# A change to a kernel

A Trainium2 kernel in raw Bass. Each change is traced through the code before it is run; then its result is given, and at the end why.

## The inputs

From the reference program:

~~~python
D_MODEL = 1024
BATCH = 1
SEQ = 128
DEPTH = 2
DEC_BATCH = 1
DEC_SEQ = 1024
PAST_LEN = 128
GRID_W = 64
N_MIXERS = 2
N_HYENA = (DEPTH + 1) // 2
N_SSD = DEPTH // 2
RMS_EPS = 1e-6
HY_SHORT_W = 3
HY_EMB = 33
HY_BANDS = (HY_EMB - 1) // 2
HY_HIDDEN = 64
HY_SHORT_DECAY_FRAC = 0.3
HY_LONG_DECAY_FRAC = 1.5
HY_DECAY_TARGET = 1e-2
HY_MAX_DECAY = math.log(HY_DECAY_TARGET) / HY_SHORT_DECAY_FRAC
HY_MIN_DECAY = math.log(HY_DECAY_TARGET) / HY_LONG_DECAY_FRAC
SSD_D_INNER = 2 * D_MODEL
SSD_HEAD_DIM = 64
SSD_HEADS = SSD_D_INNER // SSD_HEAD_DIM
SSD_GROUPS = 4
SSD_STATE = 128
SSD_CONV_W = 5
SSD_CHUNK = 128
SSD_XBC = SSD_D_INNER + 2 * SSD_GROUPS * SSD_STATE
SSD_IN = SSD_D_INNER + SSD_XBC + 2 * SSD_HEADS
N_EXPERTS = 16
EXPERT_FF = 1024
EC_FACTOR = 2
kernel_name = 'hybrid_hyena_ssd_expert_choice_dit_step'
~~~

The reference program's inputs, by name, type and shape:

~~~text
x_prompt: float32 [1, 128, 1024]
x_sample: float32 [1, 1024, 1024]
state_ssd: float32 [1, 1, 2, 32, 64, 128]
c: float32 [1, 1024]
c_ctx: float32 [1024]
norm_g: float32 [2, 2, 1024]
ada_w: float32 [2, 1024, 6144]
ada_b: float32 [2, 6144]
hy_in_w: float32 [1, 1024, 3072]
hy_in_b: float32 [1, 3072]
hy_short_w: float32 [1, 3, 3072]
hy_short_b: float32 [1, 3072]
hy_f_w1: float32 [1, 33, 64]
hy_f_b1: float32 [1, 64]
hy_f_w2: float32 [1, 64, 64]
hy_f_b2: float32 [1, 64]
hy_f_w3: float32 [1, 64, 2048]
hy_f_freq: float32 [1, 64]
hy_f_bias: float32 [1, 1024]
hy_out_w: float32 [1, 1024, 1024]
ssd_in_w: float32 [1, 1024, 5184]
ssd_conv_w: float32 [1, 5, 3072]
ssd_conv_b: float32 [1, 3072]
ssd_dt_bias: float32 [1, 2, 32]
ssd_A_log: float32 [1, 2, 32]
ssd_D: float32 [1, 32]
ssd_norm_g: float32 [1, 2048]
ssd_out_w: float32 [1, 2048, 1024]
moe_router: float32 [2, 1024, 16]
moe_w_gate: float32 [2, 16, 1024, 1024]
moe_w_up: float32 [2, 16, 1024, 1024]
moe_w_down: float32 [2, 16, 1024, 1024]
final_norm_g: float32 [1024]
~~~

## The kernel

This version passes the check below. Parts that the changes do not touch are left out, as marked.

~~~python
from contextlib import ExitStack
import numpy as np
import concourse.bass as bass
from concourse import mybir
F32 = mybir.dt.float32
F32R = mybir.dt.float32r
U32 = mybir.dt.uint32
ALU = mybir.AluOpType
ACT = mybir.ActivationFunctionType
AX = mybir.AxisListType
P = 128
D = 1024
KD = D // P
TILES = 9
CTX_ROWS = 128
LAT = 1024
TOK = CTX_ROWS + LAT
CTX, LATENT = 0, 1
EPS = 1e-6
HALF = 512
# ... lines 21 to 23 left out
HEADS = 32
# ... lines 25 to 31 left out
CAP_CTX = 2 * CTX_ROWS // EXPERTS
SLOTS = CAP_LAT + CAP_CTX
GAPPED = TOK + 2
# ... lines 35 to 44 stand in the diff
def third(h, k, piece):
    return h[:, k, piece * THIRD:(piece + 1) * THIRD]
class Chain:
    def __init__(self, eng, sem, base=0):
        self.eng, self.sem, self.base, self.n = eng, sem, base, 0
    def step(self, ins):
        ins.then_inc(self.sem, 1)
        self.n += 1
        return self.base + self.n
    def link(self, ins):
        self.eng.wait_ge(self.sem, self.step(ins))
class Mem:
    def __init__(self, nc, ctx, prefix=""):
        self.nc, self.ctx, self.prefix, self.sems = nc, ctx, prefix, []
        ctx.callback(self.clear)
# ... lines 60 to 62 left out
    def sb(self, name, shape, dt=F32):
        return self.ctx.enter_context(self.nc.sbuf_tensor(self.prefix + name, shape, dt))
    def psum(self, name="banks"):
        return self.ctx.enter_context(self.nc.psum_tensor(self.prefix + name, [P, 8, HALF], F32))
    def sem(self, name):
        sem = self.nc.alloc_semaphore(name=self.prefix + name)
        self.sems.append(sem)
        return sem
ADA_SLOTS = 4
ADA_K = KD // ADA_SLOTS
FRONT_PIECES = 4
F_ROW = 16
COND_PAD = 32
class Modulation:
# ... lines 77 to 95 stand in the diff
        eng.wait_ge(self.s_acc, ADA_SLOTS * (n + 1))
def row_blocks(a):
    return a.rearrange("(n j w) -> j n w", j=4, w=P)
def phase_front(nc, io, keep):
    mod = keep["modulation"]
    rows = mod.rows
    with ExitStack() as ctx:
        m = Mem(nc, ctx, "front_")
        RING = 3
# ... lines 105 to 107 left out
        filt = keep["filter_net"]
        filt.weights(m)
        HF = 3
        w, split = keep["hy_w"], keep["hy_split"]
        s_wh, s_wl = keep["s_hy_lead"], keep["s_hy_rest"]
# ... lines 113 to 116 left out
        hf = m.sb("h", [P, HF, KD, P])
        st = m.sb("stats", [P, 2, 3])
        pb = keep["first_banks"]
# ... lines 120 to 127 left out
        s_dve = m.sem("dve")
# ... lines 129 to 140 left out
        s_ea = m.sem("evicted_act")
        s_ed = m.sem("evicted_dve")
        s_hi = m.sem("leading_ready")
# ... lines 144 to 152 stand in the diff
        with nc.Block() as block:
            @block.sync
            def _(sp):
                sp.dma_start(cond_rows[0:8, :], io["c_ctx"].rearrange("(k p) -> k p", p=P)).then_inc(s_c, 16)
                sp.dma_start(cond_rows[8:16, :], io["c"][0].rearrange("(k p) -> k p", p=P)).then_inc(s_c, 16)
# ... lines 158 to 164 stand in the diff
                        sp.wait_ge(s_xn, t - RING + 1)
                    sp.dma_start(xr[:, b, :], src(t)).then_inc(s_x[b], 16)
                    if t:
# ... lines 168 to 175 stand in the diff
                for n, name in enumerate(("hy_f_b1", "hy_f_b2", "hy_f_freq")):
                    for half in range(2):
# ... lines 178 to 183 left out
            def _(act):
# ... lines 185 to 197 left out
                def tile_evict(t):
                    act.wait_ge(s_xt, t + 1)
                    if t == 0:
# ... lines 201 to 215 stand in the diff
                for c in range(2):
                    act.activation(cond_t[:, :, c], pb[:, 0, 8 * c:8 * c + 8], ACT.Silu).then_inc(s_silu, 1)
# ... lines 218 to 222 left out
                filt.sine(act, 0)
                tile_stats(0)
                for t in range(TILES + 2):
                    if t + 1 < TILES:
                        tile_stats(t + 1)
                    if 1 <= t <= TILES:
# ... lines 229 to 240 stand in the diff
                pe.wait_ge(s_silu, 2)
                mod.product(pe, 0, pb[:, PIECE_BANK[0], 0:P])
                pe.wait_ge(s_stage, 16 * (len(keep["param_rows"]) + 6))
# ... lines 244 to 251 stand in the diff
                pe.wait_ge(s_row, FRONT_PIECES)
# ... lines 253 to 270 stand in the diff
                dve.memset(cond_t[:, :, :], 0.0).then_inc(s_pad, 1)
                dve.memset(rows[:, :, :], 0.0).then_inc(s_rows0, 1)
                ch.link(dve.memset(keep["eps"][:, :], EPS))
                dve.memset(st[:, :, :], 0.0).then_inc(s_pad, 1)
                def piece(n):
                    mod.finished(dve, n)
# ... lines 277 to 290 left out
                    dve.tensor_scalar(xn[:, b, :], xr[:, t % RING, :], st[:, b, 2:3], None, ALU.mult).then_inc(s_xn, 1)
                def tile_evict(t):
# ... lines 293 to 301 stand in the diff
                    dve.tensor_tensor(h_lo[:, :, t * P:(t + 1) * P], hf[:, t % HF, :, :],
                                      h_hi[:, :, t * P:(t + 1) * P].bitcast(F32), ALU.subtract).then_inc(s_lo, 1)
                dve.wait_ge(s_bias, 64)
                piece(0)
                dve.wait_ge(s_tr, 4)
# ... lines 307 to 314 stand in the diff
                for h in range(2):
                    dve.tensor_copy(keep["d_skip"][h * HEAD:(h + 1) * HEAD, :], d_all[h * HEAD:(h + 1) * HEAD, 0, h::2])
                tile_position(1)
                dve.wait_ge(s_mt, 1)
                turned = pb[:, MOD_BANK, :].rearrange("p (n j w) -> p n j w", n=FRONT_PIECES, j=4)
                for c in range(2):
                    modulation_columns(dve, keep, 0, c, slice(0, KD), turned[:, 0:2, :, c], turned[:, 2:4, :, c], s_gain)
                dve.wait_ge(s_gain, 4)
                for t in range(TILES + 3):
# ... lines 324 to 326 left out
                        tile_scale(t)
                    if t >= 3:
# ... lines 329 to 339 stand in the diff
    if scale is not None:
        gains = keep["prm"][:, 3, layer * KD + ks.start:layer * KD + ks.stop]
        dve.scalar_tensor_tensor(keep["gain1"][:, layer, c, ks].rearrange("p (n j) -> p n j", j=4), scale, 1.0,
                                 gains.rearrange("p (n j) -> p n j", j=4), ALU.add, ALU.mult).then_inc(s_gain, 1)
def phase_norm(nc, io, keep, layer):
    x_rows = io["x_dram"].rearrange("(t p) d -> t p d", p=P)
    with ExitStack() as ctx:
        m = Mem(nc, ctx, f"norm{layer}_")
        RING = 4
# ... lines 349 to 351 left out
        hf = m.sb("h", [P, 2, KD, P])
        st = m.sb("stats", [P, 2, 3])
        pb = m.psum()
# ... lines 355 to 360 left out
        s_ea = m.sem("evicted_act")
        s_ed = m.sem("evicted_dve")
        s_hi = m.sem("leading_ready")
        s_lo = m.sem("trailing_ready")
# ... lines 365 to 368 left out
        with nc.Block() as block:
# ... lines 370 to 378 left out
            def _(act):
# ... lines 380 to 390 left out
                def tile_evict(t):
                    act.wait_ge(s_tr, t + 1)
                    if t >= 2:
                        act.wait_ge(s_lo, t - 1)
                    for k in range(0, 4):
                        gain, shift = args(t, k)
                        act.activation(hf[:, t % 2, k, :], pb[:, 2 * (t % 2) + k // 4, (k % 4) * P:(k % 4 + 1) * P],
                                       ACT.Identity, bias=shift, scale=gain).then_inc(s_ea, 1)
                def tile_lead(t):
                    act.wait_ge(s_ea, 4 * t + 4)
                    act.wait_ge(s_ed, 4 * t + 4)
                    act.activation(h_hi[:, :, t * P:(t + 1) * P], hf[:, t % 2, :, :], ACT.Copy).then_inc(s_hi, 1)
# ... lines 403 to 411 left out
            def _(pe):
                for t in range(TILES):
                    pe.wait_ge(s_xn, t + 1)
                    if t >= 2:
                        pe.wait_ge(s_ea, 4 * (t - 1))
                        pe.wait_ge(s_ed, 4 * (t - 1))
# ... lines 418 to 422 left out
            def _(dve):
# ... lines 424 to 431 left out
                def tile_evict(t):
                    dve.wait_ge(s_tr, t + 1)
                    if t >= 2:
                        dve.wait_ge(s_lo, t - 1)
                    for k in range(4, KD):
                        gain, shift = args(t, k)
                        dve.tensor_scalar(hf[:, t % 2, k, :], pb[:, 2 * (t % 2) + k // 4, (k % 4) * P:(k % 4 + 1) * P],
                                          gain, shift, ALU.mult, ALU.add).then_inc(s_ed, 1)
                def tile_rest(t):
                    dve.wait_ge(s_hi, t + 1)
                    dve.tensor_tensor(h_lo[:, :, t * P:(t + 1) * P], hf[:, t % 2, :, :],
                                      h_hi[:, :, t * P:(t + 1) * P].bitcast(F32), ALU.subtract).then_inc(s_lo, 1)
# ... lines 444 to 452 left out
def hyena_weights(sp, io, keep, q):
    win = io["hy_in_w"][0].rearrange("(k p) (s j c) -> p k s j c", p=P, s=3, c=P)
    sp.dma_start(keep["hy_w"][:, q % 3, :, :], win[:, :, HY_PARTS[q % 3], q // 3, :]).then_inc(keep["s_hy_w"][q % 3], 16)
def phase_hyena_in(nc, io, keep):
    mod = keep["modulation"]
    rows = mod.rows
    with ExitStack() as ctx:
        m = Mem(nc, ctx, "hyin_")
        w = keep["hy_w"]
        split = keep["hy_split"]
        filt = keep["filter_net"]
# ... lines 464 to 469 left out
        pb = keep["first_banks"]
        s_hi, s_lo = keep["s_hy_lead"], keep["s_hy_rest"]
        s_mm = m.sem("projected")
# ... lines 473 to 476 left out
        s_dve = m.sem("dve")
# ... lines 478 to 487 left out
        prm = keep["prm"]
# ... lines 489 to 492 left out
        def bank(q):
# ... lines 494 to 505 left out
        with nc.Block() as block:
            @block.sync
            def _(sp):
# ... lines 509 to 511 left out
                def vectors(layer):
                    at = 12 * layer
                    sp.wait_ge(s_row, 12 * (layer + 1) - FRONT_PIECES)
# ... lines 515 to 519 left out
                for q in range(HY_TILES):
                    if q + 3 < HY_TILES:
                        sp.wait_ge(s_lo, q + 1)
                        hyena_weights(sp, io, keep, q + 3)
                    if q + 1 < LAST:
                        mod.load(sp, q + 1 + FRONT_PIECES)
# ... lines 526 to 529 left out
                mod.finished(sp, 23)
# ... lines 531 to 534 left out
                sp.wait_ge(s_ur, HY_TILES)
                store_u(sp, LAST_BLOCK, keep["s_last_stored"])
            @block.tensor
# ... lines 538 to 551 stand in the diff
                        pe.transpose(turned_out(q), rows[:, 12 + n, :], keep["ident"][:, :])
                def turn(blk, gos):
                    b = blk % 2
# ... lines 555 to 563 left out
                for q in range(HY_TILES):
                    project(q)
                    turn_piece(q)
                    if q < LAST:
                        mod.product(pe, q + FRONT_PIECES, piece_out(q))
# ... lines 569 to 574 left out
            def _(act):
                def evict(q):
# ... lines 577 to 579 left out
                    else:
                        act.wait_ge(s_mm, q + 1)
# ... lines 582 to 588 left out
                    act.activation(pad[:, pd, THIRD + 3:GAPPED + 1].rearrange("p (a c) -> p a c", c=THIRD),
                                   pb[:, bank(q) + 1:bank(q) + 3, 0:THIRD], ACT.Identity, bias=bias).then_inc(s_ev, 1)
                    act.wait_ge(s_ev, q + 1)
                    act.activation(mid[:, pd, :], pad[:, pd, 1:1 + GAPPED], ACT.Identity,
                                   bias=prm[:, 2, 96 + part * 8 + blk:97 + part * 8 + blk],
                                   scale=prm[:, 2, 24 + part * 8 + blk:25 + part * 8 + blk]).then_inc(s_mid, 1)
                def lead(q):
                    act.wait_ge(keep["s_hy_w"][q % 3], 16 * (q // 3 + 1))
                    if q >= 2:
                        act.wait_ge(s_lo, q - 1)
                        act.wait_ge(s_mm, q - 1)
                    act.activation(split[:, q % 2, 0, :, :], w[:, q % 3, :, :], ACT.Copy).then_inc(s_hi, 1)
                def evict_u(blk, gos):
                    b = blk % 2
                    for go in gos:
# ... lines 604 to 607 left out
                        act.activation(u_rows[:, b, tiles[0]:tiles[1], :],
                                       pb[:, 6 + go % 2, 0:(tiles[1] - tiles[0]) * P].rearrange("p (a c) -> p a c", c=P),
                                       ACT.Copy).then_inc(s_ur, 1)
# ... lines 611 to 623 left out
            def _(dve):
                def rest(q):
                    dve.wait_ge(s_hi, q + 1)
                    dve.tensor_tensor(split[:, q % 2, 1, :, :], w[:, q % 3, :, :],
                                      split[:, q % 2, 0, :, :].bitcast(F32), ALU.subtract).then_inc(s_lo, 1)
                def piece(q):
# ... lines 630 to 632 left out
                    if turned is not None:
                        ks = slice(4 * (turned % 2), 4 * (turned % 2) + 4)
                        cols = turned_out(q).rearrange("p (n j w) -> p n j w", n=1, j=4)
                        for c in range(2):
                            modulation_columns(dve, keep, 1, c, ks, cols[:, :, :, c] if turned < 2 else None,
                                               cols[:, :, :, c] if turned >= 2 else None, s_gain)
                    dve.tensor_tensor(rows[:, n, :], piece_out(q), rows[:, n, :], ALU.add).then_inc(s_row, 1)
                def a_rows(layer):
                    if layer == 0:
                        dve.wait_ge(s_gin, 64)
                    dve.wait_ge(s_row, 12 * layer + 10 - FRONT_PIECES)
                    at = slice(12 * layer + 8, 12 * layer + 10)
                    dve.scalar_tensor_tensor(rows[:, at, :], rows[:, at, :], 1.0, rows[:, 2 * layer:2 * layer + 2, :],
                                             ALU.add, ALU.mult).then_inc(s_ar, 2)
                for b in range(2):
                    for at in (0, CTX_ROWS + 1, GAPPED + 1):
# ... lines 649 to 655 stand in the diff
                    if q < LAST:
                        piece(q)
                    for layer in range(2):
                        if q == 12 * layer + 10 - FRONT_PIECES:
                            a_rows(layer)
                    dve.wait_ge(s_mid, q + 1)
                    first = prm[:, 2, part * 8 + blk:part * 8 + blk + 1]
                    last = prm[:, 2, 48 + part * 8 + blk:49 + part * 8 + blk]
                    ch.link(dve.scalar_tensor_tensor(mid[:, pd, :], pad[:, pd, 0:GAPPED], first, mid[:, pd, :],
# ... lines 665 to 667 left out
                    dve.scalar_tensor_tensor(out[:, n, :], pad[:, pd, 2:2 + GAPPED], last, mid[:, pd, :],
# ... lines 669 to 686 left out
TAPS = 2 * LAT + 2 * CTX_ROWS
TAP_TILES = TAPS // P
FOLD = TAPS // 2
ROUND = 1.5 * 2.0 ** 23
TWO_PI_HI = 6.28125
TWO_PI_LO = float(2 * np.pi - 6.28125)
PI_IN = 3.1415925
# ... lines 694 to 711 stand in the diff
        self.w1 = m.sb("f_w1", [HY_EMB, HY_HID])
        self.w2 = m.sb("f_w2", [P, HY_HID])
    def load(self, eng):
        io, s_in = self.io, self.s_in
        eng.dma_start(self.z[:, :], io["zfeat"]).then_inc(s_in, 16)
        eng.dma_start(self.w1[:, :], io["hy_f_w1"][0]).then_inc(s_in, 16)
        for half in range(2):
            at = slice(half * HY_HID, (half + 1) * HY_HID)
            eng.dma_start(self.w2[at, :], io["hy_f_w2"][0]).then_inc(s_in, 16)
    def products(self, pe, pb, layer):
        pe.wait_ge(self.s_in, 64)
        if layer:
            pe.wait_ge(self.s_sin, 1)
        for n in range(self.PIECES):
            for half in range(2):
                at = slice(half * HY_HID, (half + 1) * HY_HID)
                cols = n * self.WIDTH
                if layer:
# ... lines 730 to 751 stand in the diff
        ch.link(dve.scalar_tensor_tensor(arg[:, :], turns[:, :], -TWO_PI_LO, arg[:, :], ALU.mult, ALU.add))
        dve.tensor_scalar(arg[:, :], arg[:, :], PI_IN, -PI_IN, ALU.min, ALU.max).then_inc(self.s_arg, 1)
# ... lines 754 to 767 left out
CONV_TILES = (("transforms", [P, FWD_SIZE]), ("window", [P, 2, HALF]), ("u", [P, TILES, HALF]),
# ... lines 769 to 774 left out
def conv_filter_half(sp, io, keep, h):
    at = slice(h * HALF, (h + 1) * HALF)
# ... lines 777 to 779 left out
    for back in range(2):
        sp.dma_start(w3[back * HY_HID:(back + 1) * HY_HID, :],
                     io["hy_f_w3"][0][:, back * D + h * HALF:back * D + (h + 1) * HALF]).then_inc(s_half, 16)
# ... lines 783 to 786 left out
def phase_long_conv(nc, io, keep):
    with ExitStack() as ctx:
        m = Mem(nc, ctx, "conv_")
        with ExitStack() as rounded:
            rates, win_r, ut_r, taps_r, z_r, kf_ctx_r = [
                rounded.enter_context(nc.sbuf_tensor("conv_rounded_" + name, shape, F32R)) for name, shape in CONV_TILES]
# ... lines 793 to 810 left out
        pb = m.psum()
# ... lines 812 to 822 left out
        s_dve = m.sem("dve")
# ... lines 824 to 834 left out
        filt = keep["filt"]
# ... lines 836 to 842 left out
        with nc.Block() as block:
            @block.sync
            def _(sp):
                for h in range(2):
# ... lines 847 to 850 left out
                    sp.dma_start(ut[:, :, :], io["u_dram"][:, :, h * HALF:(h + 1) * HALF]).then_inc(s_u, 16)
# ... lines 852 to 874 left out
            def _(pe):
# ... lines 876 to 883 left out
                def transform(order, leading, trailing, ctx_parts, ready, counter, free, h):
                    for at, blk in enumerate(order):
# ... lines 886 to 888 left out
                        for part in (RE, IM):
# ... lines 890 to 893 left out
                            else:
                                group, half = 2 + (blk - 2) // 2, blk % 2
                                own, other = (0, 1) if part == RE else (1, 0)
                                for which, table in ((own, 0), (other, 1 + part)):
                                    src = 2 * (group - 1) + which
# ... lines 899 to 1014 left out
            def _(dve):
                tt_ = dve.tensor_tensor
                with dve.Fori(0, 2) as h:
# ... lines 1018 to 1128 left out
                    for ct in range(CT_HALF):
                        v = vs[ct % 2]
                        dve.wait_ge(s_ve, h * CT_HALF + (ct + 1))
                        def piece(n, k=1):
# ... lines 1133 to 1169 left out
class Router:
    COLS = 32
    BATCHES = ((0, 5), (5, TILES))
    def __init__(self, m, io, keep, layer, pb, turn_bank, part_bank, small_bank):
        self.io, self.keep, self.layer = io, keep, layer
        self.turned = pb[:, turn_bank:turn_bank + 2, :]
        self.part = pb[:, part_bank, 0:P]
        self.logit = pb[:, small_bank, 0:EXPERTS]
        self.aff_t = pb[0:EXPERTS, small_bank, :]
        self.h_rows = io["h_dram"].rearrange("(t p) d -> t p d", p=P)
        self.hr = m.sb("h_rows", [P, 2, D])
        self.ht = m.sb("h_turned", [P, KD, P])
        self.vec = m.sb("vec", [P, 2, 2, D])
        self.wr = m.sb("router", [P, KD, self.COLS])
        self.adder = m.sb("adder", [P, EXPERTS])
        self.parts = m.sb("parts", [P, P])
        self.st = m.sb("stats", [P, 2, 3])
        self.top = m.sb("top", [P, 3, TILES])
        self.lg = m.sb("logits", [P, TILES, EXPERTS])
        self.ex = m.sb("ex", [P, TILES, EXPERTS])
        self.junk = m.sb("junk", [P, D])
        self.s_wr = m.sem("router_in")
        self.s_pad = m.sem("router_padded")
        self.s_add = m.sem("adder_ready")
        self.s_vec = m.sem("vectors_in")
        self.s_sq = m.sem("squared")
        self.s_rt = m.sem("root")
        self.s_dve = m.sem("router_dve")
        self.s_h = m.sem("h_ready")
        self.s_hs = [m.sem(f"h_stored{b}") for b in range(2)]
        self.s_tr = m.sem("h_transposed")
        self.s_ht = m.sem("ht_ready")
        self.s_pt = m.sem("partial_logits")
        self.s_pk = m.sem("parts_kept")
        self.s_lg = m.sem("logits")
        self.s_lk = m.sem("logits_kept")
        self.s_sh = m.sem("logits_less_max")
        self.s_ex = m.sem("exp_ready")
        self.s_af = m.sem("affinities")
        self.s_at = m.sem("affinity_transposed")
        self.s_ct = m.sem("affinity_kept")
    def load(self, sp):
        io, layer = self.io, self.layer
        sp.wait_ge(self.s_pad, 1)
        sp.dma_start(self.wr[:, :, 0:EXPERTS], io["moe_router"][layer].rearrange("(k p) e -> p k e", p=P)).then_inc(self.s_wr, 16)
        for c in range(2):
            for n, which in enumerate((V_A2, V_B2)):
                sp.dma_start(self.vec[:, c, n, :], io["vec_dram"][layer, c, which:which + 1, :].partition_broadcast(P)
                             ).then_inc(self.s_vec, 16)
# ... lines 1219 to 1323 left out
def phase_hyena_out(nc, io, keep):
    x_rows = io["x_dram"].rearrange("(t p) d -> t p d", p=P)
    with ExitStack() as ctx:
# ... lines 1327 to 1336 left out
        pb = m.psum()
# ... lines 1338 to 1344 left out
        s_lo = m.sem("trailing_ready")
        s_x = [m.sem(f"x_in{b}") for b in range(3)]
        s_mm = m.sem("projected")
# ... lines 1348 to 1358 left out
        with nc.Block() as block:
# ... lines 1360 to 1391 left out
            def _(act):
# ... lines 1393 to 1398 left out
                for half in range(2):
                    act.wait_ge(s_w[half], 16)
                    for piece in range(W_PIECES):
                        ks, cols = weight_piece(half, piece)
# ... lines 1403 to 1429 left out
            def _(pe):
                def project(t, half):
                    if half == 0:
                        pe.wait_ge(s_lo, lead_count(t))
                        if t >= 2:
                            pe.wait_ge(s_t, t - 1)
                    for k in range(KD):
                        if t == 0 and half and k % 2 == 0:
                            pe.wait_ge(s_lo, piece_count(1, k // 2))
                        for a, b in ((0, 0), (1, 0), (0, 1)):
                            ins = pe.matmul(pb[:, 2 * (t % 2) + half, :], g_parts[:, t % 2, a, k, :],
                                            w_parts[:, b, k, half * HALF:(half + 1) * HALF],
                                            start=(k == 0 and a + b == 0), stop=(k == KD - 1 and b == 1))
                    if half:
                        ins.then_inc(s_mm, 1)
# ... lines 1445 to 1460 left out
            def _(dve):
                ch = Chain(dve, router.s_dve)
                def rest_of_weights(half):
                    for piece in range(W_PIECES):
                        ks, cols = weight_piece(half, piece)
# ... lines 1466 to 1513 left out
PIECES = 6
def expert_piece(io, layer, j, expert):
    name, half = (("moe_w_gate", 0), ("moe_w_up", 0), ("moe_w_gate", 1), ("moe_w_up", 1),
                  ("moe_w_down", 0), ("moe_w_down", 1))[j]
    return io[name][layer].rearrange("e (k p) n -> p e k n", p=P)[:, expert, :, half * HALF:(half + 1) * HALF]
class Choice:
    def __init__(self, m, keep, pb):
        SEG = 64 + EXPERTS
        self.keep, self.pb = keep, pb
        self.vals = m.sb("vals", [SEG, CAP_LAT])
        self.idx = m.sb("idx", [SEG, CAP_LAT], U32)
        self.idxf = m.sb("idxf", [SEG, CAP_LAT])
        self.late = m.sb("late_half", [EXPERTS, 2, CAP_LAT])
        self.early = m.sb("early_wins", [EXPERTS, CAP_LAT])
        self.ctx_top = m.sb("ctx_top", [EXPERTS, 2, CAP_CTX])
        self.four = m.sb("ctx_slots_four_times", [EXPERTS, 2, 4, 32])
        self.s_top = m.sem("slots_chosen")
        self.s_it = m.sem("slots_transposed")
    def turn(self, pe):
        pb, keep, vals, idxf, four = self.pb, self.keep, self.vals, self.idxf, self.four
# ... lines 1534 to 1543 left out
        late, early, ctx_top, four = self.late, self.early, self.ctx_top, self.four
# ... lines 1545 to 1567 left out
        keep, pb = self.keep, self.pb
# ... lines 1569 to 1581 left out
        pb = m.psum()
        choice = Choice(m, keep, pb)
        s_dve = m.sem("dve")
# ... lines 1585 to 1619 left out
        pb = m.psum()
# ... lines 1621 to 1628 left out
        s_dve = m.sem("dve")
# ... lines 1630 to 1831 left out
        pb = m.psum()
        ring = keep["ring"]
# ... lines 1834 to 1843 left out
        s_wh = m.sem("down_leading")
        s_wl = m.sem("down_trailing")
# ... lines 1846 to 2003 left out
        keep["ring"] = m.sb("ring", [P, PIECES, KD, HALF])
# ... lines 2005 to 2044 left out
    at = z_tile_of(q) * P if x is None else INNER + x * P
# ... lines 2046 to 2060 left out
GH = HEADS // GROUPS
# ... lines 2062 to 2068 left out
def phase_ssd_in(nc, io, keep):
    with ExitStack() as ctx:
        m = Mem(nc, ctx, "ssdin_")
        w, wdt, hcol = keep["ssd_w"], keep["ssd_wdt"], keep["ssd_hcol"]
        split = m.sb("w_split", [P, 2, 2, KD, P], F32R)
# ... lines 2074 to 2084 left out
        pb = m.psum()
        s_w, s_wdt = keep["s_ssd_w"], keep["s_ssd_wdt"]
        s_hi = m.sem("w_leading")
        s_lo = m.sem("w_trailing")
        s_dts = m.sem("dt_weights_split")
        s_mm = m.sem("projected")
# ... lines 2091 to 2093 left out
        s_dve = m.sem("dve")
# ... lines 2095 to 2112 left out
        prm, rates, tri, ident = keep["prm"], keep["rates"], keep["tri"], keep["ident"]
# ... lines 2114 to 2149 left out
        with nc.Block() as block:
# ... lines 2151 to 2178 left out
                def load(q):
                    if q < TILES_IN:
                        sp.wait_ge(s_lo, q - SSD_RING + 1)
                        ssd_weight(sp, io, keep, q)
# ... lines 2183 to 2207 left out
            def _(pe):
                def project(q, half):
                    if half == 0:
                        pe.wait_ge(s_lo, q + 1)
                        if q >= 2:
                            pe.wait_ge(s_ev, q - 1)
                    ins = product3(pe, lambda piece: pb[:, bank(q) + piece, 0:THIRD],
                                   (split[:, q % 2, 0, :, :], split[:, q % 2, 1, :, :]), lambda w_, k: w_[:, k, :],
                                   keep["h_parts"], third, range(4 * half, 4 * half + 4))
                    if half == 1:
                        ins.then_inc(s_mm, 1)
# ... lines 2219 to 2613 left out
def phase_scan(nc, io, keep):
    x_rows = io["x_dram"].rearrange("(t p) d -> t p d", p=P)
    N = TILES * GROUPS
    RING = 3
    with ExitStack() as ctx:
# ... lines 2619 to 2637 left out
        pb = m.psum()
# ... lines 2639 to 2641 left out
        s_in = [m.sem(f"group_in{b}") for b in range(RING)]
# ... lines 2643 to 2667 left out
        rates, ident, tri, prm = keep["rates"], keep["ident"], keep["tri"], keep["prm"]
# ... lines 2669 to 2676 left out
        with nc.Block() as block:
            @block.sync
            def _(sp):
                def load(n):
                    t, g, r = n // GROUPS, n % GROUPS, n % RING
                    if n >= RING:
                        sp.wait_ge(s_zg, n - RING + 1)
                    src = bass.AP(io["row_dram"].tensor, (t * 2 * HEADS + g * GH) * P, [[0, P], [HEADS * P, 2], [1, GH * P]])
                    sp.dma_start(cum[:, r, :, :, :].rearrange("p d h l -> p d (h l)"), src).then_inc(s_cum[r], 16)
                    sp.dma_start(xbc[:, r, :, :], io["xbc_dram"][t, :, g, :, :]).then_inc(s_in[r], 16)
                    sp.dma_start(xg[:, r, :], io["xrow_dram"][t, :, g * GW:(g + 1) * GW]).then_inc(s_in[r], 16)
                    if t:
                        sp.dma_start(sg[:, r, :, :], io["s_dram"][t, :, g, :, :]).then_inc(s_in[r], 16)
                    sp.dma_start(zg[:, r, :, :], io["z_dram"][t, :, 4 * g:4 * g + 4, :]).then_inc(s_in[r], 16)
# ... lines 2691 to 2714 left out
            def _(pe):
# ... lines 2716 to 2721 left out
                def project(n):
                    t, g = n // GROUPS, n % GROUPS
                    pe.wait_ge(s_zg, n + 1)
                    if t == 0:
                        pe.wait_ge(s_gw, 4 * (g + 1))
                    if t >= 2 and g == 0:
                        pe.wait_ge(s_pe, t - 1)
                    for half in range(2):
                        for j in range(4):
                            k = 4 * g + j
                            ins = pe.matmul(pb[:, out_bank(t) + half, :], yc[:, n % RING, j, :], w[:, k, half * HALF:(half + 1) * HALF],
                                            start=(k == 0), stop=(k == Z_TILES - 1))
                    ins.then_inc(s_pj, 1)
# ... lines 2735 to 2769 left out
            def _(act):
# ... lines 2771 to 2775 left out
                def decays(n):
# ... lines 2777 to 2780 left out
                    for h in range(GH):
                        col = g * GH + h
# ... lines 2783 to 2811 left out
            def _(dve):
                def exponents(n):
# ... lines 2814 to 2817 left out
                    for h in range(GH):
                        col = HEADS + g * GH + h
# ... lines 2820 to 2945 left out
def build(nc, io):
    with ExitStack() as ctx:
        m = Mem(nc, ctx)
        tri = m.sb("tri", [P, 5, P])
        keep = {
# ... lines 2951 to 2954 left out
            "prm": m.sb("prm", [P, 4, 120]),
# ... lines 2956 to 2958 left out
            "s_const": ctx.enter_context(nc.semaphore("const_in")),
# ... lines 2960 to 2975 left out
        early = Mem(nc, hyena, "hyena_")
        with nc.sbuf_tensor("hyena_rounded_work", [P, KD * D], F32R) as rounded:
            keep["hyena_work_r"] = rounded
        keep["hyena_work"] = early.sb("work", [P, KD * D])
        keep["hyout_w"] = keep["hyena_work"][:, :].rearrange("p (k n) -> p k n", k=KD)
        keep["s_g_stored"] = early.sem("g_stored")
        keep["s_hyout_w"] = [early.sem(f"hyout_w_in{half}") for half in range(2)]
        until_conv = ctx.enter_context(ExitStack())
        early = Mem(nc, until_conv, "early_")
        keep["filt"] = early.sb("filt", [P, FOLD])
        keep["negt"] = early.sb("negt", [P, TAP_TILES])
        ring = early.sb("ring", [P, ADA_SLOTS, ADA_K, HALF])
        keep["s_last_stored"] = early.sem("last_block_stored")
        keep["s_negt"], keep["s_conv_half"] = early.sem("times_in"), early.sem("filter_half_in")
        rows8 = ring[:, :, :, :].rearrange("p a b c -> p (a b) c")
        keep["conv_early"] = (rows8[:, 0, :], rows8[:, 1, :], rows8[0:1, 3, :], rows8[:, 4:8, :])
        with ExitStack() as inner:
            early = Mem(nc, inner, "hyin_early_")
            keep["modulation"] = Modulation(io, keep, ring, early.sb("mod_rows", [P, 24, P]),
                                            [early.sem(f"ada_in{u}") for u in range(ADA_SLOTS)], early.sem("ada_summed"))
            keep["hy_w"] = early.sb("hyena_w", [P, 3, KD, P])
# ... lines 2997 to 3006 stand in the diff
            phase_hyena_in(nc, io, keep)
        phase_long_conv(nc, io, keep)
# ... lines 3009 to 3012 left out
        with ExitStack() as ssd:
            keep["rates"] = ssd.enter_context(nc.sbuf_tensor("rates", [P, TILES, 5, 2 * HEADS], F32))
            with ExitStack() as inner:
                keep["h_parts"] = [inner.enter_context(nc.sbuf_tensor(f"h1_{part}", [P, KD, TOK], F32R))
                                   for part in ("leading", "trailing")]
                early = Mem(nc, inner, "ssd_")
                keep["ssd_w"] = early.sb("w", [P, SSD_RING, KD, P])
                keep["ssd_wdt"] = early.sb("wdt", [P, KD, 2 * HEADS])
                keep["ssd_hcol"] = early.sb("head_columns", [2 * HEADS, 3])
                keep["s_ssd_w"] = [early.sem(f"w_in{b}") for b in range(SSD_RING)]
                keep["s_ssd_wdt"] = early.sem("dt_weights_in")
# ... lines 3024 to 3038 left out
        at = np.concatenate([np.arange(n), n - np.arange(n)])
        at[n] = 0
# ... lines 3041 to 3092 left out
    io = {n[3:]: nc.dram_tensor(n, a.shape, F32, kind="ExternalInput").ap() for n, a in arrays.items()}
# ... lines 3094 to 3100 left out
    arrays, io = lay_out(nc, inputs)
# ... lines 3102 to 3104 left out
~~~

## The check

Each version is built for the chip and then run in the instruction-level simulator with its race detector on. The run must end, and the outputs must be finite and agree with the reference within bounds. A version can fail by a data race, a semaphore race, a deadlock, NaN or inf, wrong values, a read of memory that it has not written, or a refusal by the build. The simulator fills memory that was never written with NaN and refuses most reads of bytes that still belong to an earlier tile.

## Change 1, to the kernel above

~~~diff
--- before.py
+++ after.py
@@ -35,10 +35,10 @@
 LAT_AT = CTX_ROWS + 2
 THIRD = TOK // 3
 V_G1, V_A2, V_B2, V_G2 = range(4)
-def product3(pe, out, w, w_at, h, h_k, ks=range(KD)):
+def product3(pe, out, w, w_at, h, h_k, ks=range(KD), pieces=range(3)):
     for k in ks:
         for a, b in ((0, 0), (0, 1), (1, 0)):
-            for piece in range(3):
+            for piece in pieces:
                 ins = pe.matmul(out(piece), w_at(w[a], k), h_k(h[b], k, piece),
                                 start=(k == 0 and a == 0 and b == 0), stop=(k == KD - 1 and a == 1))
     return ins
@@ -77,19 +77,29 @@
     def __init__(self, io, keep, ring, rows, s_in, s_acc):
         self.keep, self.ring, self.rows, self.s_in, self.s_acc = keep, ring, rows, s_in, s_acc
         self.ada = io["ada_w"].rearrange("l (u k p) n -> p l u k n", p=P, u=ADA_SLOTS)
+    def load_ahead(self, sp, n):
+        at, half = n * HALF, ADA_SLOTS // 2
+        for v in range(2):
+            us = slice(v * half, (v + 1) * half)
+            sp.dma_start(self.ahead[:, n - 1, us, :, :], self.ada[:, 0, us, :, at:at + HALF]).then_inc(self.s_ahead[n - 1][v], 16)
     def load(self, sp, n):
         layer, at = n // 12, n % 12 * HALF
         for u in range(ADA_SLOTS):
             if n:
-                sp.wait_ge(self.s_acc, ADA_SLOTS * (n - 1) + u + 1)
+                sp.wait_ge(self.s_acc, (ADA_SLOTS * (n - 1) if n > FRONT_PIECES else 0) + u + 1)
             sp.dma_start(self.ring[:, u, :, :], self.ada[:, layer, u, :, at:at + HALF]).then_inc(self.s_in[u], 16)
     def product(self, pe, n, out):
+        ahead = 1 <= n < FRONT_PIECES
+        ring = self.ahead[:, n - 1, :, :, :] if ahead else self.ring
         for u in range(ADA_SLOTS):
-            pe.wait_ge(self.s_in[u], 16 * (n + 1))
+            if not ahead:
+                pe.wait_ge(self.s_in[u], 16 * (n - FRONT_PIECES + 2 if n else 1))
+            elif u % 2 == 0:
+                pe.wait_ge(self.s_ahead[n - 1][u // 2], 16)
             for k in range(ADA_K):
                 for j in range(4):
                     ins = pe.matmul(out[32 * j:32 * j + 32, :], self.keep["cond_t"][:, u * ADA_K + k, :],
-                                    self.ring[:, u, k, j * P:(j + 1) * P],
+                                    ring[:, u, k, j * P:(j + 1) * P],
                                     start=(u == 0 and k == 0), stop=(u == ADA_SLOTS - 1 and k == ADA_K - 1))
             ins.then_inc(self.s_acc, 1)
     def finished(self, eng, n):
@@ -144,9 +154,15 @@
         s_lo = m.sem("trailing_ready")
         h_hi, h_lo = keep["h_parts"]
         PIECE_BANK = (3, 4, 3, 4)
+        WEIGHTS_BEHIND = (2, 3)
+        ACT_K = 5
+        THIRDS_BEHIND = {5: ((0, 0),), 6: ((1, 0),), 8: ((0, 1), (1, 1))}
         PARAM_BANK, MOD_BANK = 7, 4
         def src(t):
             return io["x_prompt"][0] if t == 0 else io["x_sample"][0, (t - 1) * P:t * P, :]
+        def turned_x(k):
+            bank = 6 if k < 4 else 5 if k < ACT_K else 7
+            return pb[:, bank, (k % 4) * P:(k % 4 + 1) * P]
         def args(t, k):
             c = CTX if t == 0 else LATENT
             return keep["gain1"][:, 0, c, k:k + 1], keep["shift1"][:, 0, c, k:k + 1]
@@ -158,7 +174,7 @@
                 filt.load(sp)
                 mod.load(sp, 0)
                 for n in range(1, FRONT_PIECES):
-                    mod.load(sp, n)
+                    mod.load_ahead(sp, n)
                 for t in range(TILES):
                     b = t % RING
                     if t >= RING:
@@ -168,8 +184,9 @@
                         if t >= 3:
                             sp.wait_ge(s_add, t - 2)
                         sp.dma_start(pos[:, t % 2, :], io["pos"][(t - 1) * P:t * P, :]).then_inc(s_pos[t % 2], 16)
-                for q in range(3):
-                    hyena_weights(sp, io, keep, q)
+                    if t in WEIGHTS_BEHIND:
+                        hyena_weights(sp, io, keep, t - WEIGHTS_BEHIND[0])
+                hyena_weights(sp, io, keep, 2)
                 mod.load(sp, FRONT_PIECES)
             @block.gpsimd
             def _(pool):
@@ -201,15 +218,15 @@
                         act.wait_ge(s_gain, 4)
                     if t >= HF:
                         act.wait_ge(s_lo, t - HF + 1)
-                    for k in range(0, 4):
+                    for k in range(0, ACT_K):
                         gain, shift = args(t, k)
-                        act.activation(hf[:, t % HF, k, :], pb[:, 2 * (t % 2) + k // 4, (k % 4) * P:(k % 4 + 1) * P],
+                        act.activation(hf[:, t % HF, k, :], turned_x(k),
                                        ACT.Identity, bias=shift, scale=gain).then_inc(s_ea, 1)
                 def tile_lead(t):
                     if t == 0:
                         act.wait_ge(filt.s_mm, 2)
-                    act.wait_ge(s_ea, 4 * t + 4)
-                    act.wait_ge(s_ed, 4 * t + 4)
+                    act.wait_ge(s_ea, ACT_K * (t + 1))
+                    act.wait_ge(s_ed, (KD - ACT_K) * (t + 1))
                     act.activation(h_hi[:, :, t * P:(t + 1) * P], hf[:, t % HF, :, :], ACT.Copy).then_inc(s_hi, 1)
                 act.wait_ge(s_ct, 1)
                 act.wait_ge(s_pad, 2)
@@ -229,12 +246,18 @@
                         tile_evict(t - 1)
                     if t >= 2:
                         tile_lead(t - 2)
-                    if t == TILES:
-                        for q in range(2):
-                            act.wait_ge(keep["s_hy_w"][q], 16)
-                            act.activation(split[:, q, 0, :, :], w[:, q, :, :], ACT.Copy).then_inc(s_wh, 1)
+                    if t in WEIGHTS_BEHIND:
+                        q = t - WEIGHTS_BEHIND[0]
+                        act.wait_ge(keep["s_hy_w"][q], 16)
+                        act.activation(split[:, q, 0, :, :], w[:, q, :, :], ACT.Copy).then_inc(s_wh, 1)
             @block.tensor
             def _(pe):
+                def project(q, piece):
+                    pe.wait_ge(s_wl, q + 1)
+                    pe.wait_ge(s_lo, 3 * piece + 3)
+                    product3(pe, lambda piece: pb[:, 3 * q + piece, 0:THIRD],
+                             (split[:, q, 0, :, :], split[:, q, 1, :, :]), lambda w_, k: w_[:, k, :],
+                             keep["h_parts"], third, pieces=(piece,))
                 pe.wait_ge(keep["s_const"], 16)
                 pe.wait_ge(s_c, 32)
                 pe.transpose(pb[:, 0, 0:16], cond_rows[:, :], keep["ident"][0:16, 0:16]).then_inc(s_ct, 1)
@@ -244,8 +267,8 @@
                 for n, cnt in enumerate(keep["param_counts"]):
                     pe.transpose(pb[:, PARAM_BANK, n * P:n * P + cnt], stage[0:cnt, n, :],
                                  keep["ident"][0:cnt, 0:cnt]).then_inc(s_tr, 1)
+                filt.products(pe, pb, 0)
                 mod.product(pe, 1, pb[:, PIECE_BANK[1], 0:P])
-                filt.products(pe, pb, 0)
                 for n in range(2, FRONT_PIECES):
                     pe.wait_ge(s_row, n - 1)
                     mod.product(pe, n, pb[:, PIECE_BANK[n], 0:P])
@@ -253,18 +276,20 @@
                 for n in range(FRONT_PIECES):
                     ins = pe.transpose(pb[:, MOD_BANK, n * P:(n + 1) * P], rows[:, n, :], keep["ident"][:, :])
                 ins.then_inc(s_mt, 1)
+                filt.products(pe, pb, 1)
                 pe.wait_ge(s_done, 4)
-                filt.products(pe, pb, 1)
-                pe.wait_ge(filt.s_arg, 1)
                 for t in range(TILES):
                     pe.wait_ge(s_xn, t + 1)
-                    if t >= 2:
-                        pe.wait_ge(s_ea, 4 * (t - 1))
-                        pe.wait_ge(s_ed, 4 * (t - 1))
+                    if t:
+                        pe.wait_ge(s_ea, ACT_K * t)
+                        pe.wait_ge(s_ed, (KD - ACT_K) * t)
                     for k in range(KD):
-                        ins = pe.transpose(pb[:, 2 * (t % 2) + k // 4, (k % 4) * P:(k % 4 + 1) * P],
+                        ins = pe.transpose(turned_x(k),
                                            xn[:, t % 2, k * P:(k + 1) * P], keep["ident"][:, :])
                     ins.then_inc(s_xt, 1)
+                    if t in THIRDS_BEHIND:
+                        for q, piece in THIRDS_BEHIND[t]:
+                            project(q, piece)
             @block.vector
             def _(dve):
                 ch = Chain(dve, s_dve)
@@ -293,9 +318,9 @@
                     dve.wait_ge(s_xt, t + 1)
                     if t >= HF:
                         dve.wait_ge(s_lo, t - HF + 1)
-                    for k in range(4, KD):
+                    for k in range(ACT_K, KD):
                         gain, shift = args(t, k)
-                        dve.tensor_scalar(hf[:, t % HF, k, :], pb[:, 2 * (t % 2) + k // 4, (k % 4) * P:(k % 4 + 1) * P],
+                        dve.tensor_scalar(hf[:, t % HF, k, :], turned_x(k),
                                           gain, shift, ALU.mult, ALU.add).then_inc(s_ed, 1)
                 def tile_rest(t):
                     dve.wait_ge(s_hi, t + 1)
@@ -307,8 +332,8 @@
                 for n, cnt in enumerate(keep["param_counts"]):
                     dve.tensor_copy(keep["prm"][:, n, 0:cnt], pb[:, PARAM_BANK, n * P:n * P + cnt]).then_inc(s_done, 1)
                 dve.wait_ge(s_done, 4)
+                filt.angles(dve, pb, 0)
                 piece(1)
-                filt.angles(dve, pb, 0)
                 piece(2)
                 piece(3)
                 dve.wait_ge(s_d, 16)
@@ -329,11 +354,13 @@
                         tile_rest(t - 3)
                     if 1 <= t <= TILES:
                         tile_evict(t - 1)
-                    if t == TILES:
-                        for q in range(2):
-                            dve.wait_ge(s_wh, q + 1)
-                            dve.tensor_tensor(split[:, q, 1, :, :], w[:, q, :, :], split[:, q, 0, :, :].bitcast(F32),
-                                              ALU.subtract).then_inc(s_wl, 1)
+                    if t - 1 in WEIGHTS_BEHIND:
+                        q = t - 1 - WEIGHTS_BEHIND[0]
+                        dve.wait_ge(s_wh, q + 1)
+                        dve.tensor_tensor(split[:, q, 1, :, :], w[:, q, :, :], split[:, q, 0, :, :].bitcast(F32),
+                                          ALU.subtract).then_inc(s_wl, 1)
+                    if t == 0:
+                        filt.first_angle(dve, pb, 1)
 def modulation_columns(dve, keep, layer, c, ks, shift, scale, s_gain):
     if shift is not None:
         dve.tensor_copy(keep["shift1"][:, layer, c, ks].rearrange("p (n j) -> p n j", j=4), shift).then_inc(s_gain, 1)
@@ -538,14 +565,12 @@
             def _(pe):
                 def project(q):
                     pe.wait_ge(s_lo, q + 1)
-                    if q == 1:
-                        pe.wait_ge(filt.s_arg, 2)
                     if q >= 2:
                         pe.wait_ge(s_ev, q - 1)
                         pe.wait_ge(s_row, min(q - 1, LAST))
                     product3(pe, lambda piece: pb[:, bank(q) + piece, 0:THIRD],
                              (split[:, q % 2, 0, :, :], split[:, q % 2, 1, :, :]), lambda w_, k: w_[:, k, :],
-                             keep["h_parts"], third).then_inc(s_mm, 1)
+                             keep["h_parts"], third, pieces=(2,) if q < 2 else range(3)).then_inc(s_mm, 1)
                 def turn_piece(q):
                     n = turned_piece(q)
                     if n is not None:
@@ -649,7 +674,7 @@
                         w_ = 2 if at == CTX_ROWS + 1 else 1
                         dve.memset(pad[:, b, at:at + w_], 0.0).then_inc(s_zero, 1)
                 ch = Chain(dve, s_dve)
-                filt.angles(dve, pb, 1)
+                filt.other_angles(dve, 1)
                 for q in range(HY_TILES):
                     blk, n = q // 3, q % 3
                     part, pd = HY_PARTS[n], q % 2
@@ -694,18 +719,19 @@
 class Filter:
     PIECES = 3
     WIDTH = FOLD // PIECES
-    BANK = (0, 5)
-    def __init__(self, nc, m, io, filt, prm, columns, later):
+    def __init__(self, nc, m, io, filt, prm, columns, later, mod):
         self.io, self.filt, self.col = io, filt, columns
         self.bias, self.freq = [prm[:, 3, F_ROW + n:F_ROW + n + 1] for n in range(2)], prm[:, 3, F_ROW + 2:F_ROW + 3]
         with ExitStack() as until_lead:
             self.z, arg, turns = [until_lead.enter_context(nc.sbuf_tensor("filter_" + name, shape, F32)) for name, shape in
                                   (("clock", [HY_EMB, TAPS]), ("angle", [P, FOLD]), ("turns", [P, FOLD]))]
-        self.arg, self.turns = (arg, later[:, 0:FOLD]), (turns, later[:, FOLD:2 * FOLD])
+            mod.ahead = until_lead.enter_context(nc.sbuf_tensor("pieces_ahead", [P, FRONT_PIECES - 1, ADA_SLOTS, ADA_K, HALF], F32))
+        self.arg, self.turns = (arg, filt), (turns, later)
         self.h1 = turns
         self.s_in = m.sem("filter_in")
         self.s_mm = m.sem("filter_layer")
         self.s_dve = m.sem("filter_dve")
+        self.s_first = m.sem("angle_summed")
         self.s_arg = m.sem("angle_ready")
         self.s_sin = m.sem("sine_ready")
     def weights(self, m):
@@ -730,22 +756,29 @@
                     w, src = self.w2[at, :], self.h1[at, cols:cols + self.WIDTH]
                 else:
                     w, src = self.w1[:, :], self.z[:, half * FOLD + cols:half * FOLD + cols + self.WIDTH]
-                ins = pe.matmul(pb[at, self.BANK[layer] + n, 0:self.WIDTH], w, src, start=True, stop=True)
+                ins = pe.matmul(pb[at, n, 0:self.WIDTH], w, src, start=True, stop=True)
         ins.then_inc(self.s_mm, 1)
     def sine(self, act, layer):
         act.wait_ge(self.s_arg, layer + 1)
         act.activation((self.h1, self.filt)[layer][:, :], self.arg[layer][:, :], ACT.Sin).then_inc(self.s_sin, 1)
     def angles(self, dve, pb, layer):
-        ch = Chain(dve, self.s_dve, layer * 7)
-        arg, turns, col = self.arg[layer], self.turns[layer], self.col
+        self.first_angle(dve, pb, layer)
+        self.other_angles(dve, layer)
+    def first_angle(self, dve, pb, layer):
+        ch = Chain(dve, self.s_dve)
+        arg, col = self.arg[layer], self.col
         if layer == 0:
             for n in range(2):
                 ch.link(dve.tensor_tensor(col[:, n:n + 1], self.bias[n], self.freq, ALU.mult))
         else:
             dve.wait_ge(self.s_sin, 1)
         dve.wait_ge(self.s_mm, layer + 1)
-        ch.link(dve.tensor_scalar(arg[:, :].rearrange("p (a c) -> p a c", c=self.WIDTH), pb[:, self.BANK[layer]:self.BANK[layer] + self.PIECES, 0:self.WIDTH],
-                                  self.freq, col[:, layer:1 + layer], ALU.mult, ALU.add))
+        dve.tensor_scalar(arg[:, :].rearrange("p (a c) -> p a c", c=self.WIDTH), pb[:, 0:self.PIECES, 0:self.WIDTH],
+                          self.freq, col[:, layer:1 + layer], ALU.mult, ALU.add).then_inc(self.s_first, 1)
+    def other_angles(self, dve, layer):
+        ch = Chain(dve, self.s_dve, 2 + 4 * layer)
+        arg, turns = self.arg[layer], self.turns[layer]
+        dve.wait_ge(self.s_first, layer + 1)
         ch.link(dve.tensor_scalar(turns[:, :], arg[:, :], 1 / (2 * np.pi), ROUND, ALU.mult, ALU.add))
         ch.link(dve.tensor_scalar(turns[:, :], turns[:, :], ROUND, None, ALU.subtract))
         ch.link(dve.scalar_tensor_tensor(arg[:, :], turns[:, :], -TWO_PI_HI, arg[:, :], ALU.mult, ALU.add))
@@ -2997,10 +3030,11 @@
             keep["s_hy_w"] = [early.sem(f"hyena_w_in{b}") for b in range(3)]
             keep["hy_split"] = early.sb("w_split", [P, 2, 2, KD, P], F32R)
             keep["s_hy_lead"], keep["s_hy_rest"] = early.sem("w_leading"), early.sem("w_trailing")
-            later = keep["hyena_work"][:, 5 * GAPPED:5 * GAPPED + 2 * FOLD]
+            later = keep["hyena_work"][:, 5 * GAPPED:5 * GAPPED + FOLD]
+            keep["modulation"].s_ahead = [[early.sem(f"piece{n}_in{v}") for v in range(2)] for n in range(1, FRONT_PIECES)]
             keep["first_banks"] = early.psum()
             columns = early.sb("filter_columns", [P, 2])
-            keep["filter_net"] = Filter(nc, early, io, keep["filt"], keep["prm"], columns, later)
+            keep["filter_net"] = Filter(nc, early, io, keep["filt"], keep["prm"], columns, later, keep["modulation"])
             keep["h_parts"] = [inner.enter_context(nc.sbuf_tensor(f"h0_{part}", [P, KD, TOK], F32R))
                                for part in ("leading", "trailing")]
             phase_front(nc, io, keep)
~~~

### Trace

1. Hunks in order.
- `product3` gains `pieces`.
- `Modulation` gains `load_ahead`, and `load` and `product` get new counts. They touch `ring`, `ahead`, `s_in`, `s_ahead` and `s_acc`.
- Front constants: `turned_x` uses banks 6, 5 and 7, with `ACT_K` = 5.
- SP: pieces 1..3 go to `ahead`, and hyena weights 0 and 1 are loaded inside the tile loop.
- ACT: five evictions per tile, new `s_ea`/`s_ed` counts, weight leads at t = 2 and 3.
- PE: `project(q, piece)`, filter products moved, single-buffered transposes.
- DVE: evicts k = 5..7, `filt.angles` moved, weight rests at t = 3 and 4, `first_angle` of layer 1 at t = 0.
- `hyena_in`: PE loses the `s_arg` wait and does only piece 2 for q < 2; DVE calls `other_angles`.
- `Filter`: layer 1 uses banks 0..2, `arg[1]` = `filt`, `turns[1]` = `later`, new `s_first`, and `ahead` is allocated in `until_lead`.
- `build`: `later` is halved; `s_ahead` is six semaphores.

2. Does `ahead` fit where `h_parts` later lies? `TAPS` is 2304 and `FOLD` is 1152. Per partition: z 9216 B, angle 4608, turns 4608, `ahead` 3·4·2·512·4 = 49152. The sum is 67584 B. `h_parts` needs 2·8·1152·4 = 73728 B from the same start. The peak does not grow, and the front tensors, allocated later, stay clear of `ahead`.

3. Can h writes reach `ahead` before PE has read it? `ahead` spans 18432..67584, so it lies under both `h_hi` and `h_lo`. The first `h_hi` write waits on `filt.s_mm` 2 (`if t == 0`). That increment is on `filt.products(pe, pb, 1)`, which PE issues after products 1..3, and the Trainium skill's TensorE page says matmuls start and complete in program order. `tile_rest` waits on `s_hi`, so `h_lo` follows. z and h1 are read by PE before the same increment. `arg[0]` is read by `sine(0)`, which `products(1)` waits for through `s_sin` 1. The overlay is ordered.

4. Ring counts. `product(0)` waits on `s_in[u]` 16. `load(4)` waits on `s_acc` 0+u+1, which is `product(0)` done with slot u; `product(4)` waits on 16·(4−4+2) = 32. `load(5)` waits on 16+u+1, which is `product(4)` slot u, since `s_acc` still counts pieces 1..3; `product(5)` waits on 48. n = 23: load waits on 88+u+1 and product on 336 = 16·21; the loads are 0 and 4..23, 21 in all. They agree.

5. `load_ahead`: the destination is [P,2,2,512], and `self.ada[:, 0, us, :, at:at+HALF]` has the same shape. Each (n, v) has its own semaphore with one DMA; PE waits on 16 at u = 0 and u = 2, covering slots 0,1 and 2,3. `mod.ahead` is set in the `Filter` constructor and `s_ahead` just before it, both ahead of `phase_front`.

6. Banks before the tile loop. Bank 0 holds the cond transpose; ACT reads it and PE waits on `s_silu` 2 before anything else, so `products(0)` into banks 0..2 is free. Layer 1 into banks 0..2 waits on `s_sin` 1, behind `s_arg` 1, behind `first_angle(0)`, which was the reader. So the removed `s_arg` 1 wait is implied. The pieces alternate banks 3 and 4: `product(2)` waits on `s_row` 1 and `product(3)` on `s_row` 2. MOD in bank 4 waits on `s_row` 4. Bank 7 holds parameters; `pe.wait_ge(s_done, 4)` still stands before the tiles.

7. Tile banks. k 0..3 go to bank 6, k 4 to bank 5 column 0, k 5..7 to bank 7 columns 128..511. ACT reads 6 and 5, DVE reads 7. At t = 1 PE waits on `s_ea` 5 and `s_ed` 3; at t = 8 on 40 and 24. Every eviction of the previous tile is done before PE writes again. `tile_lead(0)` waits on 5 and 3, `tile_lead(8)` on 45 and 27, the totals. No access shares a bank with another engine.

8. Does `project` overwrite live data? It writes bank 0 at t = 5, bank 3 at t = 6, and banks 1 and 4 at t = 8. Banks 0..2 were read by `first_angle(1)` at DVE t = 0; PE first waits on `s_wl` 1, raised at DVE t = 3, and `s_lo` 3, raised at DVE t = 5. The DVE queue is strict FIFO, and the later DVE instruction finishes behind the earlier one; `tile_scale` and the evictions lie between. Bank 4 was last read by `modulation_columns`, and DVE passes `s_gain` 4 before its loop. Bank 3 held piece 2, read before `s_row` 3. Closed.

9. Do the operands exist? Piece 0 covers columns 0..383, tiles 0..2, with `s_lo` 3; piece 1 covers tiles 3..5, with `s_lo` 6. `s_lo` follows `s_hi`, so both parts are written. `split[:, q, 0]` is covered through `s_wh` then `s_wl`. Start is at k 0 with (0,0), stop at k 7 with a = 1, so each bank gets one whole group.

10. Deadlock by hand.
- DVE t = 0: `tile_scale(0)` raises `s_xn`; then `first_angle(1)` needs `s_mm` 2, which PE reaches before its tiles, needing only `s_row` 4 and `s_sin`. `s_sin` needs `s_arg` 1, which DVE raised before piece(1).
- PE t = 1 needs DVE evict(0) at DVE t = 1 and ACT evict(0) at ACT t = 1.
- ACT t = 2 waits on weight 0, issued by SP at t = 2 with no ring wait. ACT t = 3 waits on weight 1, issued after SP t = 3, which needs `s_xn` 1 and `s_add` 1.
- DVE t = 3 waits on `s_wh` 1 from ACT t = 2, which needs only `s_ed` 3 and `s_xt` 2 of earlier trips.
- PE t = 5 waits on `s_lo` 3 after issuing its own transposes; DVE t = 5 does rest(2) before evict(4). PE t = 8 waits on `s_lo` 6, DVE t = 8 rest(5), needing `s_hi` 6 from ACT t = 7.

No cycle appears, though lines 324-326 and the stats code are left out.

11. Filter chain counts. Layer 0: two links in `first_angle`, then base 2 and four links, ending at 6. Layer 1 makes no link in `first_angle`; base 2+4 = 6 matches. `s_first` reaches 1 then 2, and `other_angles` waits on layer+1. `col[:, 1]` was written in layer 0.

12. `filt` as `arg[1]`: it is written at DVE t = 0, finished in `hyena_in`, then `sine(1)` reads and writes it in place with equal patterns after `s_arg` 2. Layer 1 `turns` takes the first FOLD of `later`, inside the former range.

13. `hyena_in`: the removed `s_arg` 2 wait guarded old filter banks 5..7, which layer 1 no longer uses. Pieces 0 and 1 stay in `first_banks`; for q < `LAST` ACT waits on `s_row` q+1, which DVE raises behind the modulation product that PE issues after `project(q)`, and in-order PE covers the earlier pieces. `bank(q)` is left out, and its first two values must be 0 and 3. `pb[:, bank(q)+1:bank(q)+3, …]` and the wait pairs fit two sets of three with u in 6 and 7. `lead(2)` still waits on `s_mm` 1 before reusing `split`.

14. Weighing. Nothing printed breaks. The riskiest access is the `h_hi`/`h_lo` write over `ahead`, closed by `act.wait_ge(filt.s_mm, 2)`. Next is bank 0 reuse by `project`, closed by the `s_wl` and `s_lo` waits. The remaining doubt lies in `bank(q)` and the omitted waits. The forecast is a pass.

Verdict before the run: it passes the check (chance of passing: 86 in 100).

### Result

The version passed the check. It also gave the right result on a Trainium2 chip.

## Why change 1 passed

A near version failed with a data race:

~~~text
PsumBankConflict: PSUM bank conflict (core 0): Activation READ(hyin_early_banks) and the earlier DVE READ(hyin_early_banks) both use PSUM bank 7, partitions 0-31, and nothing orders them: the earlier instruction is DVE instruction #36 and engine Activation is only synchronized with DVE instructions through #31.
[cut]
~~~

From that version to this one:

~~~diff
--- before.py
+++ after.py
@@ -161,4 +161,7 @@
         def src(t):
             return io["x_prompt"][0] if t == 0 else io["x_sample"][0, (t - 1) * P:t * P, :]
+        def turned_x(k):
+            bank = 6 if k < 4 else 5 if k < ACT_K else 7
+            return pb[:, bank, (k % 4) * P:(k % 4 + 1) * P]
         def args(t, k):
             c = CTX if t == 0 else LATENT
@@ -218,5 +221,5 @@
                     for k in range(0, ACT_K):
                         gain, shift = args(t, k)
-                        act.activation(hf[:, t % HF, k, :], pb[:, 6 + k // 4, (k % 4) * P:(k % 4 + 1) * P],
+                        act.activation(hf[:, t % HF, k, :], turned_x(k),
                                        ACT.Identity, bias=shift, scale=gain).then_inc(s_ea, 1)
                 def tile_lead(t):
@@ -282,5 +285,5 @@
                         pe.wait_ge(s_ed, (KD - ACT_K) * t)
                     for k in range(KD):
-                        ins = pe.transpose(pb[:, 6 + k // 4, (k % 4) * P:(k % 4 + 1) * P],
+                        ins = pe.transpose(turned_x(k),
                                            xn[:, t % 2, k * P:(k + 1) * P], keep["ident"][:, :])
                     ins.then_inc(s_xt, 1)
@@ -318,5 +321,5 @@
                     for k in range(ACT_K, KD):
                         gain, shift = args(t, k)
-                        dve.tensor_scalar(hf[:, t % HF, k, :], pb[:, 6 + k // 4, (k % 4) * P:(k % 4 + 1) * P],
+                        dve.tensor_scalar(hf[:, t % HF, k, :], turned_x(k),
                                           gain, shift, ALU.mult, ALU.add).then_inc(s_ed, 1)
                 def tile_rest(t):
~~~

The fragile place is the split of one tile's evictions between two engines that run at the same time. After `s_xt`, ACT reads k = 0..4 and DVE reads k = 5..7, and nothing orders those reads against each other. `bank = 6 if k < 4 else 5 if k < ACT_K else 7` gives ACT banks 6 and 5 and DVE bank 7 alone. PE refills them only after `ACT_K * t` and `(KD - ACT_K) * t` evictions.

The near version used `6 + k // 4`. With `ACT_K = 5`, k = 4 fell into bank 7, column 0, beside DVE's k = 5..7. The message names an Activation read and an earlier DVE read, both in bank 7 and unordered. The pair is likely ACT's k = 4 and a DVE `tensor_scalar` of the same tile, since ACT's first eviction waits for `s_gain` 4, behind the parameter copies from bank 7.

The rule is in the message and in the Trainium skill's PSUM page: two engines, even both reading and at disjoint columns, may not use one bank and quadrant at once. Before the change, k = 0..3 and 4..7 split exactly at the bank boundary, `k // 4`.

The trace in hindsight. Step 7 decided it: "ACT reads 6 and 5, DVE reads 7". Its closing words, "No access shares a bank with another engine", are false: PE writes banks 5, 6 and 7, ordered by `s_xt`, `s_ea` and `s_ed`. Step 10 says ACT t = 2 "needs only `s_ed` 3 and `s_xt` 2"; that trip also waits for `s_ea` 5, for `filt.s_mm` 2 in `tile_lead(0)`, and for `s_hy_w[0]` 16, whose DMA is issued without a ring wait. The same step says that PE reaches `s_mm` 2 "needing only `s_row` 4 and `s_sin`"; PE also waits on the way for loads, among them the filter's `s_in` 64 and the `s_ahead` semaphores. Step 14 ranks the h writes over `ahead` first and leaves the engine split out. Step 13 rested on the left-out `bank(q)`, and step 10 on the left-out stats and scale code; the pass settles both doubts for this version.

To carry over. When the share of tiles evicted by ACT and DVE moves off a multiple of the blocks per PSUM bank, list the banks each engine touches between two waits, reads against reads included.
